# A change to a kernel

A Trainium2 kernel in raw Bass. Each change is traced through the code before it is run; then its result is given, and at the end why.

## The inputs

From the reference program:

~~~python
D_MODEL = 1024
BATCH = 1
SEQ = 256
DEPTH = 1
HEAD_DIM = 64
N_DIFF_HEADS = D_MODEL // 256
DIFF_WIDTH = N_DIFF_HEADS * 2 * HEAD_DIM
N_NAT_HEADS = D_MODEL // 128
NAT_WIDTH = N_NAT_HEADS * HEAD_DIM
MIX_WIDTH = DIFF_WIDTH + NAT_WIDTH
GRID_W = 64
NAT_KH_MAX = 8
NAT_KW = 16
Q_BLOCK = 128
N_EXPERTS = 32
TOP_K = 4
D_FF_EXPERT = D_MODEL
SWIGLU_LIMIT = 7.0
SWIGLU_ALPHA = 1.702
MOE_BLOCK = 128
RMS_EPS = 1e-6
DEPTH_2 = 2
N_ATT_HEADS = 8
ATT_WIDTH = N_ATT_HEADS * HEAD_DIM
N_CONV_GROUPS = 8
CONV_WIDTH = 512
MIX_WIDTH_2 = ATT_WIDTH + CONV_WIDTH
IN_COLS = 4 * ATT_WIDTH + 4 * CONV_WIDTH
CONV_K = 3
DILATED_CONFIGS = ((128, 1), (512, 4), (2048, 16))
NUM_BUCKETS = 32
MAX_DISTANCE = 1024
EPS = 1e-6
NEG = -1e30
FORCE_SCORE = 1e4
SB_HEADS = 8
SB_W = SB_HEADS * HEAD_DIM
NSA_HEADS = 8
NSA_GROUPS = 2
NSA_HPG = NSA_HEADS // NSA_GROUPS
NSA_W = NSA_HEADS * HEAD_DIM
NSA_KV_W = NSA_GROUPS * HEAD_DIM
CMP_LEN = 32
CMP_STRIDE = 16
SEL_BLOCK = 64
SEL_TOPN = 4
def setup_inputs(seed=0):
    out = dict(first_inputs(seed))
    for name, value in second_inputs(seed + 1).items():
        if name != "x":
            out[name + "_2"] = value
    for name, value in third_inputs(seed + 2).items():
        if name != "x":
            out[name + "_3"] = value
    return out
def setup_inputs(seed=0):
    import zlib
    import numpy as np
    out = dict(_drawn_inputs(seed))
    spreads = {}
    factors = {'g_pre_mix': 3.369,
     'g_post_mix': 2.96,
     'lam_k1': 4.096,
     'lam_q2': 4.107,
     'g_subln': 2.759,
     'nat_rpb': 4.662,
     'g_post_ffn': 7.256,
     'b_router': 3.089,
     'b1': 8.0,
     'b2': 8.0,
     'post_norm_g_2': 2.689,
     'norm_mix_3': 8.0,
     'norm_ffn_3': 64.0,
     'nsa_cmp_pe_3': 40.928,
     'hgrn_norm_3': 23.129,
     'norm_final_3': 7.753}
    for name, (base, spread) in spreads.items():
        noise = np.random.default_rng([zlib.crc32(name.encode()), seed]).standard_normal(out[name].shape)
        drawn = base * np.exp(spread * noise) if base else spread * noise
        out[name] = jnp.asarray(drawn.astype(out[name].dtype))
    for name, factor in factors.items():
        out[name] = (out[name] * factor).astype(out[name].dtype)
    return out
~~~

## The kernel

This version passes the check below. Parts that the changes do not touch are left out, as marked.

~~~python
from contextlib import ExitStack
import numpy as np
import concourse.bass as bass
from concourse import mybir
F32 = mybir.dt.float32
U32 = mybir.dt.uint32
ALU = mybir.AluOpType
ACT = mybir.ActivationFunctionType
AX = mybir.AxisListType.X
ADD, SUB, MUL, MAX, MIN = ALU.add, ALU.subtract, ALU.mult, ALU.max, ALU.min
D = 1024
EPS = 1e-6
NEG = -1e30
NE = 32
CAP = 64
class Queue:
    def __init__(self, sem, chained):
        self.sem, self.n, self.prog, self.seen, self.chained, self.vals = sem, 0, [], {}, chained, {}
    def last(self):
        return (self.sem, self.n)
    def wait(self, *toks):
        for sem, val in toks:
            if val > self.seen.get(sem.name, 0):
                self.seen[sem.name] = val
                self.prog.append(lambda e, s=sem, v=val: e.wait_ge(s, v))
    def op(self, fn, *toks, sig=True, chain=None):
        if self.chained if chain is None else chain:
            self.wait(self.last())
        self.wait(*toks)
        if not sig:
            self.prog.append(fn)
            return None
        self.n += 1
        self.prog.append(lambda e, f=fn: f(e).then_inc(self.sem, 1))
        return (self.sem, self.n)
    def load_value(self, key, ap, *toks):
        self.wait(*toks)
# ... lines 38 to 57 left out
class Loads:
    def __init__(self, q, sems):
        self.q, self.sems, self.n = q, sems, 0
    def start(self, out, in_, *toks):
        sem = self.sems[self.n % len(self.sems)]
        val = 16 * (self.n // len(self.sems))
        self.n += 1
        self.q.wait(*toks, (sem, val))
        self.q.prog.append(lambda e: e.dma_start(out, in_).then_inc(sem, 16))
        return (sem, val + 16)
class Ring:
    def __init__(self, bufs):
        self.bufs, self.idle = list(bufs), [(j, ()) for j in range(len(bufs))]
    def take(self):
        assert self.idle, "every buffer is in use"
        j, readers = self.idle.pop(0)
        return j, self.bufs[j], readers
    def free(self, j, *toks):
        self.idle.append((j, toks))
    def add(self, buf, *toks):
        self.bufs.append(buf)
        self.idle.insert(0, (len(self.bufs) - 1, toks))
    def drop(self, n):
        keep = len(self.bufs) - n
        assert len(self.idle) == len(self.bufs)
        self.gone = [t for j, toks in self.idle if j >= keep for t in toks]
        self.idle = [x for x in self.idle if x[0] < keep]
        self.bufs = self.bufs[:keep]
# ... lines 86 to 97 left out
def finish(steps):
    for _ in steps:
        pass
def constants():
# ... lines 102 to 105 left out
    parts = {}
# ... lines 107 to 109 left out
    cs = np.clip(c - 8, 0, 48)
    inside = (c[None, :] >= cs[:, None]) & (c[None, :] < cs[:, None] + 16)
    parts["nat"] = np.tile(np.where(inside, 0.0, NEG), (2, 4))
# ... lines 113 to 127 left out
    parts["slots"] = np.tile(np.arange(64.0), (128, 2))
    parts["iota16"] = np.tile(np.arange(16.0), (128, 1))
    parts["iota128"] = np.tile(np.arange(128.0), (128, 1))
# ... lines 131 to 134 left out
    return np.ascontiguousarray(np.concatenate(list(parts.values()), axis=1).astype(np.float32)), at
def bucket_index():
    rel = np.arange(-255, 256)
# ... lines 138 to 209 left out
def program(nc, ins, con_at, out):
    ctx = ExitStack()
    with ctx:
# ... lines 213 to 216 left out
        T = Queue(sem("s_pe"), False)
        V = Queue(sem("s_dve"), True)
        A = Queue(sem("s_act"), True)
        G = Queue(sem("s_pool"), True)
        S = Queue(sem("s_sp"), False)
        ld = Loads(S, [sem(f"s_ld{i}") for i in range(16)])
        X_ = sb("X", 2048)
        H_ = sb("H", 2048)
        HT_ = sb("HT", 2048)
# ... lines 226 to 229 left out
        ar = sb("ar", AR)
        X = X_[:, :].rearrange("p (q d) -> p q d", q=2)
        H = H_[:, :].rearrange("p (q d) -> p q d", q=2)
        HT = HT_[:, :].rearrange("p (k t) -> p k t", k=8)
        banks = Ring([ctx.enter_context(nc.psum_tensor(f"ps{i}", [128, 512], F32)) for i in range(8)])
        wr = Ring([wbuf[:, i * 4096:(i + 1) * 4096] for i in range(4)])
# ... lines 236 to 241 left out
        def col(n=1):
            used[0] += n
            assert used[0] <= 1024
            return sc[:, used[0] - n:used[0]]
        def arena(start, sizes):
            out_, o = [], start
            for n in sizes:
                out_.append(ar[:, o:o + n])
                o += n
            assert o <= AR, o
            return out_
        def fence():
            toks = [q.last() for q in (T, V, A, G)]
            for q in (T, V, A, G):
                q.wait(*toks)
            return toks
        def tt(q, o, a, b, op, *w):
            return q.op(lambda e: e.tensor_tensor(o, a, b, op), *w)
        def ts(q, o, a, s1, s2, op0, op1, *w):
            if op1 is None:
                return q.op(lambda e: e.tensor_scalar(o, a, s1, None, op0), *w)
            return q.op(lambda e: e.tensor_scalar(o, a, s1, s2, op0, op1), *w)
        def stt(o, a, s, b, op0, op1, *w):
            return V.op(lambda e: e.scalar_tensor_tensor(out=o, in0=a, scalar=s, in1=b, op0=op0, op1=op1), *w)
        def act(o, a, f, *w, scale=1.0, bias=0.0, accum=None):
            if accum is not None:
                return A.op(lambda e: e.activation(o, a, f, bias=bias, scale=scale, accum_out=accum), *w)
            return A.op(lambda e: e.activation(o, a, f, bias=bias, scale=scale), *w)
        def copy(q, o, a, *w):
            if q is A:
                return A.op(lambda e: e.activation(o, a, ACT.Copy), *w)
            return q.op(lambda e: e.tensor_copy(o, a), *w)
        def recip(o, a, *w):
            return V.op(lambda e: e.reciprocal(o, a), *w)
        def reduce(o, a, op, *w):
            return V.op(lambda e: e.tensor_reduce(o, a, AX, op), *w)
        def fill(q, o, v, *w):
            return q.op(lambda e: e.memset(o, v), *w)
        def mm(o, l, r, *w, start=True, stop=True, sig=False):
            return T.op(lambda e: e.matmul(o, l, r, start=start, stop=stop), *w, sig=sig)
        def tr(o, a, *w, sig=False):
            n = a.shape[0]
            return T.op(lambda e: e.transpose(o, a, ident[0:n, 0:n]), *w, sig=sig)
        def load_w(src, n=4096):
            j, buf, rel = wr.take()
            return j, buf[:, 0:n], ld.start(buf[:, 0:n], src, *rel)
        def row(name, a=0, b=None):
            r = ins[name][0:1, a:b if b is not None else ins[name].shape[1]]
            return bass.AP(r.tensor, r.offset, [[0, 128], [1, r.shape[1]]])
        def rows_steps(chunks, lhs, sink, *w, width=512, nk=8):
            for c, src in enumerate(chunks):
                j, buf, tok = load_w(src, nk * width)
# ... lines 294 to 303 left out
        def cols_steps(src, rhs, sink, *w):
            j, buf, tok = load_w(src)
# ... lines 306 to 327 left out
        def transposed(src, dst, *w, nk=8):
            for q in range(2):
                for k0 in range(0, nk, 4):
                    b, ps, rel = banks.take()
                    for k in range(k0, k0 + 4):
                        t = tr(ps[:, (k - k0) * 128:(k - k0 + 1) * 128], src[:, q, k * 128:k * 128 + 128], *rel, *w,
                               sig=(k == k0 + 3))
                    banks.free(b, copy(A, dst[:, k0:k0 + 4, q * 128:q * 128 + 128],
                                       ps[:, :].rearrange("p (k t) -> p k t", k=4), t))
            return A.last()
        def rstd_of(src, tmp, *w):
            s, m, r, o = col(2), col(2), col(2), col(2)
            for q in range(2):
                act(tmp, src[:, q, :], ACT.Square, *w, accum=s[:, q:q + 1])
            t = ts(V, m, s, 1.0 / D, EPS, MUL, ADD, A.last())
            t = act(r, m, ACT.Sqrt, t)
            recip(o, r, t)
            return o
        def normed(r, gain, shift, *w):
            for q in range(2):
                t = stt(H[:, q, :], X[:, q, :], r[:, q:q + 1], gain, MUL, MUL, *w)
                if shift is not None:
                    t = tt(V, H[:, q, :], H[:, q, :], shift, ADD)
            return transposed(H, HT, t)
        def add_normed(tmp, gain, *w):
            r = rstd_of(H, tmp, *w)
            for q in range(2):
                stt(H[:, q, :], H[:, q, :], r[:, q:q + 1], gain, MUL, MUL)
                tt(V, X[:, q, :], X[:, q, :], H[:, q, :], ADD)
            return V.last()
        def to_H(c, q, ps, t):
            return copy(A, H[:, q, c * 512:c * 512 + 512], ps[:, :], t)
        def sigmoid_of(o, a, *w):
            return act(o, a, ACT.Sigmoid, *w)
        t_con = ld.start(con[:, :], ins["con"])
        t_x = ld.start(X_[:, :], ins["x"])
        cc, cs = col(16), col(16)
        t_c = ld.start(cc, ins["ccol"])
        for q in (T, V, A, G):
            q.wait(t_con, t_x)
        t = act(cs, cc, ACT.Sigmoid, t_c)
# ... lines 369 to 375 stand in the diff
                b, ps, rel = banks.take()
                for k in range(8):
                    tp = mm(ps[:, :], CB[:, k, :], wv[:, k, :], tok, t, *rel, start=(k == 0), stop=(k == 7), sig=(k == 7))
                wr.free(j, tp)
                o = MOD[:, c * 512:c * 512 + 512]
                banks.free(b, tt(V, o, o, ps[:, :], ADD, tp, tb))
                yield
        def softmax(s, n, r, *w, gate=None):
            m, z = col(2), col(2)
            reduce(m, s, MAX, *w)
            t = ts(V, m, m, -0.125, None, MUL, None)
            yield
            for q in range(2):
                t2 = act(s[:, q, :], s[:, q, :], ACT.Exp, t, scale=0.125, bias=m[:, q:q + 1], accum=z[:, q:q + 1])
            yield
            recip(r, z, t2)
        def turned(s, pt_ring, t, n=256):
            b, ps, rel = banks.take()
            for kt in range(2):
                for q in range(2):
                    tp = tr(ps[:, kt * 256 + q * 128:kt * 256 + q * 128 + 128], s[:, q, kt * 128:kt * 128 + 128],
                            t, *rel, sig=(kt == 1 and q == 1))
            j, pt, prel = pt_ring.take()
            tc = copy(A, pt, ps[:, :], tp, *prel)
            banks.free(b, tc)
            return j, pt, tc, tp
        def scores(qT, kT, head, *w, khead=None):
            kh = head if khead is None else khead
            o = 64 * (head % 2)
            b, ps, rel = banks.take()
            for q in range(2):
                t = mm(ps[:, q * 256:q * 256 + 256], qT[o:o + 64, (head // 2) * 256 + q * 128:(head // 2) * 256 + q * 128 + 128],
                       kT[o:o + 64, (kh // 2) * 256:(kh // 2) * 256 + 256], *rel, *w, sig=(q == 1))
            return b, ps[:, :].rearrange("p (q k) -> p q k", q=2), t
        def attention_one():
            MOD, dq, dk, nq, nk, dv, nv, MIXf, O, SS, PP, CBf, GA = arena(0, [6144] + [1024] * 6 + [2048, 1024, 5 * 512, 3 * 512,
                                                                                   1024, 4096])
            CB = CBf.rearrange("p (k n) -> p k n", k=8)
            t_g = ld.start(GA, row("gains"))
            finish(modulation([ins["ada"][c] for c in range(6)], MOD[:, 0:3072], CB, 0, row("b_ada", 0, 3072)))
            sh1, sc1, gt1, sh2, sc2, gt2 = (MOD[:, i * D:i * D + D] for i in range(6))
            stt(sc1, sc1, 1.0, GA[:, 0:D], ADD, MUL, t_g)
            tt(V, gt1, gt1, GA[:, D:2 * D], MUL)
            MIX = MIXf.rearrange("p (k t) -> p k t", k=8)
            r = rstd_of(X, H[:, 0, :])
            t = normed(r, sc1, sh1, V.last(), A.last())
            cols_of(ins["win"][0], HT, cols_to(dq), t)
            cols_of(ins["win"][1], HT, cols_to(dk))
            def rows_to(dst, n=512):
                return lambda c, q, ps, t: copy(A, dst[:, q * n:q * n + n], ps[:, 0:n], t)
            rows_of([ins["win"][2]], HT, rows_to(dv))
            def more_projections():
                yield from cols_steps(ins["win"][3], HT, cols_to(nq))
                yield from cols_steps(ins["win"][4], HT, cols_to(nk))
                yield from rows_steps([ins["win"][5]], HT, rows_to(nv))
            def more_modulation():
                yield from modulation([ins["ada"][c] for c in range(6, 12)], MOD[:, 3072:6144], CB, 0, row("b_ada", 3072, 6144))
                stt(sc2, sc2, 1.0, GA[:, 2 * D:3 * D], ADD, MUL)
                tt(V, gt2, gt2, GA[:, 3 * D:4 * D], MUL)
            t_qkv = A.last()
            lv, gs = O[:, 0:256], H[:, 0, 0:128]
            t_l = ld.start(lv, row("lam"), *[q.last() for q in (T, V, A, G)])
            t_gs = ld.start(gs, row("gsub"))
            ls, lam = col(2), col(1)
            lp = H[:, 0, 128:256].rearrange("p (m d) -> p m d", m=2)
            lw = lv.rearrange("p (m c d) -> p m c d", m=2, c=2)
            tt(V, lp, lw[:, :, 0, :], lw[:, :, 1, :], MUL, t_l)
            t = reduce(ls, lp, ADD)
            t = act(ls, ls, ACT.Exp, t)
            tt(V, lam, ls[:, 0:1], ls[:, 1:2], SUB, t)
            ts(V, lam, lam, 0.2, None, ADD, None)
            ts(V, gs, gs, 0.8, None, MUL, None, t_gs)
            S2 = Ring([SS[:, i * 512:i * 512 + 512] for i in range(5)])
            P2 = Ring([PP[:, i * 512:i * 512 + 512] for i in range(3)])
            O4 = O.rearrange("p (q h e) -> p q h e", q=2, h=4)
            def diff(h):
                maps = []
                for m in range(2):
# ... lines 454 to 458 left out
                    maps.append((j, s, col(2)))
                    yield
                for j, s, r in maps:
                    yield from softmax(s, 256, r)
                s0, s1, r0, r1 = maps[0][1], maps[1][1], maps[0][2], maps[1][2]
                for q in range(2):
                    ts(V, s1[:, q, :], s1[:, q, :], r1[:, q:q + 1], lam, MUL, MUL)
# ... lines 466 to 523 left out
        def route(MOD):
            sh2, sc2 = MOD[:, 3 * D:4 * D], MOD[:, 4 * D:5 * D]
            WR, BR, GT, LG, RP, EX = arena(6144, [256, 32, 64, 64, 64, 64])
            t_w = ld.start(WR, ins["wr"], *[q.last() for q in (T, V, A, G)])
# ... lines 528 to 532 left out
            for q in range(2):
                for k in range(8):
                    t2 = mm(ps[:, q * 32:q * 32 + 32], HT[:, k, q * 128:q * 128 + 128], wv[:, k, :], t, t_w, *rel,
# ... lines 536 to 541 left out
            top, nm, z = col(16), col(2), col(2)
            ti, tf = col(16).bitcast(U32), col(16)
# ... lines 544 to 562 left out
        def experts(MOD, gates, chosen):
            gt2 = MOD[:, 5 * D:6 * D]
            ALLQ = (T, V, A, G)
# ... lines 566 to 571 left out
            now = [q.last() for q in ALLQ]
# ... lines 573 to 609 left out
            for q in ALLQ:
                q.wait(*more[0][2], *more[1][2], t_b1, t_pl)
# ... lines 612 to 634 left out
            def up(e, x, bg, bl, tm_r, xe_r, eb):
                jx, xe, tx = x
                bufs = []
                for gl, bk in ((0, bg), (1, bl)):
# ... lines 639 to 649 left out
                    if gl == 0:
# ... lines 651 to 654 left out
                        t_s = act(s, g, ACT.Sigmoid, tg, scale=1.702)
# ... lines 656 to 660 left out
            def turn(a, bk, at_r, tm_r):
# ... lines 662 to 666 left out
                ja, at, rel = at_r.take()
# ... lines 668 to 670 left out
            def down(e, a, bk, y_r, at_r):
                ja, at, ta = a
# ... lines 673 to 730 left out
            for e in range(NE + 1):
                if e < NE:
                    for q in ALLQ:
                        q.load_value(e, cnt[0:1, e:e + 1])
                    W[e] = [load_w(ins["w1"][4 * e + c]) for c in range(2)]
                    W[e] += [load_w(ins["w1"][4 * e + c]) for c in range(2, 4)]
# ... lines 737 to 739 left out
                    ebs.free(je, T.last())
                    for j, _, _ in W[e]:
                        wr.free(j, T.last())
# ... lines 743 to 745 left out
                    W[e] += [load_w(ins["w2"][2 * e + c]) for c in range(2)]
# ... lines 747 to 749 left out
                    break
                if prev is not None:
                    scatter(prev[0], 0, prev[1], (banks, banks), sgs, sts, ys)
                second_half_more(e)
                for j, _, _ in W[e][4:]:
                    wr.free(j, T.last())
                prev = (e, y)
# ... lines 757 to 780 stand in the diff
            cols_of(w[1], HT, cols_to(k_))
            rows_of([w[2]], HT, lambda c, q, ps, t: copy(A, v_[:, q * 512:q * 512 + 512], ps[:, :], t))
            t_qkv = A.last()
            jn, BNb, t_nb = load_w(ins["relb"])
            BN = BNb.rearrange("p (h q k) -> p h q k", h=8, q=2)
            S2 = Ring([SS[:, i * 512:i * 512 + 512] for i in range(4)])
            P2 = Ring([PP[:, i * 512:i * 512 + 512] for i in range(3)])
            cw = CW.rearrange("p (l k m) -> p l k m", l=2, k=3)
            uz = u.rearrange("p (m t) -> p m t", m=4)
            def gates_and_convolution():
                yield from cols_steps(w[4], HT, cols_to(u))
                yield from cols_steps(w[6], HT, cols_to(cg))
                t_z = tt(G, u, u, cg, MUL, A.last())
                yield from cols_steps(w[5], HT, cols_to(bg))
                yield from cols_steps(w[7], HT, cols_to(gc))
                cv = H[:, 1, :].rearrange("p (m t) -> p m t", m=4)
                for m in range(4):
                    w0, w1, w2 = (cw[:, n, k, m:m + 1] for k in range(3))
                    ts(V, cv[:, m, :], uz[:, m, :], w1, None, MUL, None, t_z, t_cw)
                    stt(cv[:, m, 1:256], uz[:, m, 0:255], w0, cv[:, m, 1:256], MUL, ADD)
                    stt(cv[:, m, 0:255], uz[:, m, 1:256], w2, cv[:, m, 0:255], MUL, ADD)
                t_cv = V.last()
                yield from cols_steps(w[3], HT, cols_to(ga))
                sg, sa = cg, H[:, 0, :]
                t_sg = act(sg, gc, ACT.Sigmoid, t_z)
                t_sa = act(sa, ga, ACT.Sigmoid)
                tt(G, gc, gc, sg, MUL, t_sg)
# ... lines 808 to 813 stand in the diff
                s = s.rearrange("p (q k) -> p q k", q=2)
                banks.free(b, stt(s, BN[:, h, :, :], 8.0, ps, MUL, ADD, t, t_nb, *rel))
                tt(V, s, s, C("dil").rearrange("p (q k) -> p q k", q=2), ADD)
                yield
                r = col(2)
                yield from softmax(s, 256, r)
                for q in range(2):
                    t = ts(V, s[:, q, :], s[:, q, :], r[:, q:q + 1], None, MUL, None)
# ... lines 822 to 826 left out
                for kt in range(2):
                    t = mm(ps[:, 0:256], v_[:, kt * 512 + (h // 2) * 128:kt * 512 + (h // 2) * 128 + 128],
                           pt[:, kt * 256:kt * 256 + 256], tc, *rel, start=(kt == 0), stop=(kt == 1), sig=(kt == 1))
                P2.free(jp, t)
                o = 64 * (h % 2)
                banks.free(b, copy(V, MIX[o:o + 64, h // 2, :], ps[o:o + 64, 0:256], t))
            interleave([dilated(h) for h in range(8)], 3, gates_and_convolution())
# ... lines 834 to 847 stand in the diff
            P2 = Ring([PP[:, i * 512:i * 512 + 512] for i in range(4)])
            def region(off, sizes):
                o, res = off, []
                for n in sizes:
                    res.append(R[:, o:o + n])
                    o += n
                assert o <= 9 * 1024
                return res
            def rows_to(dst, n=512, lo=0, hi=512):
                return lambda c, q, ps, t: copy(A, dst[:, q * n:q * n + n], ps[:, lo:hi], t)
            sq, sk, sv, ON, SX, nq, kv, vr = region(0, [1024, 1024, 1024, 256, 3 * 1024, 1024, 1024, 560])
            def next_projections():
                yield from cols_steps(W[3], HT, cols_to(nq))
                yield from cols_steps(W[4], HT, cols_to(kv))
                yield from rows_steps([ins["kvr3"]], HT, rows_to(vr, 280, 0, 280), width=280)
            cols_of(W[0], HT, cols_to(sq), t_h)
            cols_of(W[1], HT, cols_to(sk))
            rows_of([W[2]], HT, rows_to(sv))
            t_sb = A.last()
            fill(V, ON, 1.0)
            SB = Ring([SX[:, i * 1024:i * 1024 + 1024] for i in range(3)])
            before = C("before").rearrange("p (q k) -> p q k", q=2)
            def stick(h):
# ... lines 871 to 875 left out
                banks.free(b, ts(V, s, ps, 0.125, None, MUL, None, t, *rel, *xrel))
                t = stt(L, s, -1.0, s, MUL, MIN)
                yield
                act(L, L, ACT.Exp, t)
                yield
                t = act(L, L, ACT.Ln, bias=1.0)
# ... lines 882 to 911 left out
            now = [q.last() for q in (T, V, A, G)]
# ... lines 913 to 930 left out
            for g in range(2):
                o = 64 * g
                T.wait(T.last())
                for j in range(32):
                    t2 = mm(ps[0:64, g * 16:g * 16 + 15], wc[o:o + 64, 0, j, :], xp[o:o + 64, 0, :, j], t, t_wc, *rel,
# ... lines 936 to 940 left out
            for g in range(2):
                o = 64 * g
                T.wait(T.last())
                for j in range(32):
                    t2 = mm(ps[0:15, g * 64:g * 64 + 64], xp[o:o + 64, 1, :, j], wc[o:o + 64, 1, j, :], t, *rel,
# ... lines 946 to 952 left out
            def nsa(g, p):
# ... lines 954 to 960 left out
                jc, c, crel = cz.take()
# ... lines 962 to 1010 left out
            A.wait(t_kc)
# ... lines 1012 to 1015 left out
            now = [q.last() for q in (T, V, A, G)]
# ... lines 1017 to 1042 left out
            for h in range(4):
                q_, k_, f_ = (a[:, h * 256:h * 256 + 256] for a in (qh, kh, fh))
                fill(V, SF, 1.0, T.last())
                for grp in range(2):
                    j, buf, rel = hb.take()
# ... lines 1048 to 1063 left out
                    for s in range(2):
# ... lines 1065 to 1068 left out
                        pv = ps[:, :].rearrange("p (l t) -> p l t", l=4)
# ... lines 1070 to 1084 left out
                iv = [ih[:, s * 512 + h * 128:s * 512 + h * 128 + 128] for s in range(2)]
                mm(ps[:, 0:128], at[:, 0, 0:128], iv[0], t, t_i, *rel)
                mm(ps[:, 128:256], at[:, 0, 128:256], iv[0], start=True, stop=False)
                t = mm(ps[:, 128:256], at[:, 1, 0:128], iv[1], start=False, stop=True, sig=True)
                ov = OH.rearrange("p (q h e) -> p q h e", q=2, h=4)
                banks.free(b, copy(V, ov[:, :, h, :], ps[:, 0:256].rearrange("p (q e) -> p q e", q=2), t))
            finish(merge_gates)
            sqv, so = KQ[:, 0:1024].rearrange("p (g e) -> p g e", g=8), col(8)
            Og = OH.rearrange("p (g e) -> p g e", g=8)
            t_hn = ld.start(SS[:, 0:512], row("gains3", 3 * D, 3 * D + 512), T.last(), V.last())
            tt(V, sqv, Og, Og, MUL, T.last())
            reduce(so, sqv, ADD)
            t = ts(V, so, so, 1.0 / 128, EPS, MUL, ADD)
            t = act(so, so, ACT.Sqrt, t)
            recip(so, so, t)
# ... lines 1100 to 1110 left out
            fence()
            for n in range(3):
                def merge(c, q, ps, t, n=n):
                    o, g = H[:, q, c * 512:c * 512 + 512], gm[:, q, n, c * 512:c * 512 + 512]
                    if n == 0:
                        return tt(V, o, ps[:, :], g, MUL, t)
                    t = tt(V, g, ps[:, :], g, MUL, t)
                    tt(V, o, o, g, ADD)
                    return t
                rows_of([ins["wbr3"][2 * n + c] for c in range(2)], OT[:, n, :, :], merge, t_ot, V.last(), nk=4)
            transposed(H, HT, V.last())
            def residual(c, q, ps, t):
                o = X[:, q, c * 512:c * 512 + 512]
                return tt(V, o, o, ps[:, :], ADD, t)
# ... lines 1125 to 1136 stand in the diff
            QT = QTf.rearrange("p (m t) -> p m t", m=8)
# ... lines 1138 to 1270 stand in the diff
        S.wait(t_o)
        @block.sync
        def _(e):
            S.run(e)
        @block.gpsimd
        def _(e):
            G.run(e)
        @block.scalar
        def _(e):
            A.run(e)
        @block.tensor
        def _(e):
            T.run(e)
        @block.vector
        def _(e):
            V.run(e)
def kernel(**inputs):
    import concourse.bacc as bacc
    from concourse.bass_utils import run_bass_kernel_spmd
# ... lines 1290 to 1292 left out
    ins = {k: nc.dram_tensor(k + "_in", v.shape, F32, kind="ExternalInput").ap() for k, v in arrays.items()}
    out = nc.dram_tensor("out", (128, 2 * D), F32, kind="ExternalOutput").ap()
    program(nc, ins, con_at, out)
    r = run_bass_kernel_spmd(nc, [{k + "_in": v for k, v in arrays.items()}], core_ids=[0])
    return r.results[0]["out"].reshape(128, 2, D).transpose(1, 0, 2).reshape(1, 256, D)
~~~

## The check

Each version is built for the chip and then run in the instruction-level simulator with its race detector on. The run must end, and the outputs must be finite and agree with the reference within bounds. A version can fail by a data race, a semaphore race, a deadlock, NaN or inf, wrong values, a read of memory that it has not written, or a refusal by the build. The simulator fills memory that was never written with NaN and refuses most reads of bytes that still belong to an earlier tile.

## Change 1, to the kernel above

~~~diff
--- before.py
+++ after.py
@@ -369,7 +369,7 @@
         t_cs = tt(V, cs, cs, cc, MUL, t)
         def modulation(chunks, MOD, CB, c0, bias, *w):
             tb = ld.start(MOD, bias, *w)
-            t = copy(V, CB, cs[:, c0:c0 + 8].rearrange("p (k o) -> p k o", o=1).to_broadcast([128, 8, 128]), t_cs, *w)
+            t = copy(G, CB, cs[:, c0:c0 + 8].rearrange("p (k o) -> p k o", o=1).to_broadcast([128, 8, 128]), t_cs, *w)
             for c, src in enumerate(chunks):
                 j, buf, tok = load_w(src)
                 wv = buf.rearrange("p (k n) -> p k n", k=8)
@@ -757,24 +757,28 @@
             for i in range(2):
                 banks.free(more[i][0], V.last(), A.last(), T.last())
             wr.drop(2)
-            fence()
+            toks = fence()
             copy(V, H_[:, :], ACf)
             add_normed(TMf[:, 0:1024], gt2, V.last())
-            fence()
-        def layer_two(n):
-            MOD, GA, CBf = arena(0, [3072, 2048, 1024])
-            CB = CBf.rearrange("p (k n) -> p k n", k=8)
-            now = [q.last() for q in (T, V, A, G)]
-            t_g = ld.start(GA, row("gains2", 2048 * n, 2048 * n + 2048), *now)
-            finish(modulation([ins["ada2"][6 * n + c] for c in range(6)], MOD, CB, 8, row("b_ada2", 3072 * n, 3072 * n + 3072), *now))
-            sh, scl, gt = (MOD[:, i * D:i * D + D] for i in range(3))
+            return toks
+        def modulation_two(n, toks):
+            MOD, = arena(20072 - 3072 if n else 0, [3072])
+            GA, CBf = arena(20072, [2048, 1024])
+            t_g = ld.start(GA, row("gains2", 2048 * n, 2048 * n + 2048), *toks)
+            yield from modulation([ins["ada2"][6 * n + c] for c in range(6)], MOD, CBf.rearrange("p (k n) -> p k n", k=8), 8,
+                                  row("b_ada2", 3072 * n, 3072 * n + 3072), *toks)
+            scl, gt = MOD[:, D:2 * D], MOD[:, 2 * D:3 * D]
             stt(scl, scl, 1.0, GA[:, 0:D], ADD, MUL, t_g)
             tt(V, gt, gt, GA[:, D:2 * D], MUL)
-            fence()
+        def layer_two(n, toks):
+            MOD, = arena(20072 - 3072 if n else 0, [3072])
+            sh, scl, gt = (MOD[:, i * D:i * D + D] for i in range(3))
+            r = rstd_of(X, H[:, 0, :], V.last())
+            if n == 0:
+                finish(modulation_two(0, toks))
             q_, k_, v_, ga, u, bg, cg, gc, MIXf, SS, PP, CW = arena(3072, [1024] * 8 + [2048, 4 * 512, 3 * 512, 24])
             MIX = MIXf.rearrange("p (k t) -> p k t", k=8)
-            t_cw = ld.start(CW, ins["conv"], V.last(), G.last())
-            r = rstd_of(X, H[:, 0, :])
+            t_cw = ld.start(CW, ins["conv"], V.last(), G.last(), *toks)
             t = normed(r, scl, sh, A.last())
             w = [ins["win2"][8 * n + c] for c in range(8)]
             cols_of(w[0], HT, cols_to(q_), t)
@@ -808,6 +812,8 @@
                 tt(G, gc, gc, bg, MUL)
                 tt(G, MIX[:, 4:8, :], cv, gc.rearrange("p (m t) -> p m t", m=4), MUL, t_cv)
                 tt(G, ga, ga, sa, MUL, t_sa)
+                if n == 0:
+                    yield from modulation_two(1, [q.last() for q in (T, V, A, G)])
             def dilated(h):
                 b, ps, t = scores(q_, k_, h, t_qkv)
                 j, s, rel = S2.take()
@@ -834,14 +840,14 @@
             wr.free(jn, V.last())
             tt(V, MIX[:, 0:4, :], MIX[:, 0:4, :], ga.rearrange("p (m t) -> p m t", m=4), MUL, G.last())
             rows_of([ins["wout2"][2 * n + c] for c in range(2)], MIX, to_H, V.last(), G.last())
+            toks = fence()
             add_normed(SS[:, 0:1024], gt, A.last())
-            fence()
-        def mixer_three():
+            return toks
+        def mixer_three(toks):
             OTf, GM, G3, SS, PP, R = arena(0, [3 * 1024, 6144, 1024, 4 * 512, 4 * 512, 9 * 1024])
             OT = OTf.rearrange("p (b m t) -> p b m t", b=3, m=4)
-            now = [q.last() for q in (T, V, A, G)]
-            t_g = ld.start(G3, row("gains3", 0, D), *now)
-            r = rstd_of(X, H[:, 0, :])
+            r = rstd_of(X, H[:, 0, :], V.last())
+            t_g = ld.start(G3, row("gains3", 0, D), *toks)
             t_h = normed(r, G3, None, t_g, A.last())
             W = [ins["win3"][c] for c in range(15)]
             S2 = Ring([SS[:, i * 512:i * 512 + 512] for i in range(4)])
@@ -1125,12 +1131,12 @@
             rows_of([ins["wout3"][c] for c in range(2)], HT, residual, A.last())
             fence()
         def peer():
-            NJ = 64
-            GTf, SK, G3, QTf, KE, TI = arena(0, [NJ * 256, 2048, 1024, 2048, 128, 3 * 256])
-            RT, = arena(16384 + 2048 + 1024 + 2048 + 128 + 768, [2176])
+            NJ = 32
+            BUFf, SK, QTf, W1, W2, KE, TI = arena(0, [2 * NJ * 256, 2048, 2048, 1800, 256, 128, 3 * 256])
+            G3 = QTf[:, 0:1024]
             now = [q.last() for q in (T, V, A, G)]
             t_g = ld.start(G3, row("gains3", D, 2 * D), *now)
-            t_k = ld.start(KE, ins["keys"])
+            t_k = ld.start(KE, ins["keys"], *now)
             r = rstd_of(X, H[:, 0, :])
             normed(r, G3, None, t_g, A.last())
             fence()
@@ -1138,133 +1144,169 @@
             for c in range(2):
                 cols_of(ins["wq3"][c], HT, cols_to(QTf[:, c * 1024:c * 1024 + 1024]), A.last())
             t_q = A.last()
-            Hf = H_[:, :]
-            W1, W2, W3 = GTf[:, 0:2048], GTf[:, 2048:4096], GTf[:, 4096:6144]
+            W3 = H_[:, :]
             TI3 = TI.rearrange("p (n t) -> p n t", n=3)
             iota16 = C("iota16")
-            for q in range(2):
-                sv = SK.rearrange("p (h a k) -> p h a k", h=8, a=2)
-                for a in range(2):
-                    for h0 in (0, 4):
+            accs = [banks.take() for _ in range(4)]
+            first_rel = [r for a in accs for r in a[2]]
+            buf = [BUFf[:, i * NJ * 256:(i + 1) * NJ * 256] for i in range(2)]
+            read = [[], []]
+            filled = {}
+            def best_keys():
+                for q in range(2):
+                    sv = SK.rearrange("p (h a k) -> p h a k", h=8, a=2)
+                    for a in range(2):
+                        for h0 in (0, 4):
+                            b, ps, rel = banks.take()
+                            for hh in range(4):
+                                t = mm(ps[:, hh * 128:hh * 128 + 128], QT[64 * a:64 * a + 64, h0 + hh, q * 128:q * 128 + 128],
+                                       KE[64 * a:64 * a + 64, :], t_q, t_k, *rel, sig=(hh == 3))
+                            banks.free(b, copy(A, sv[:, h0:h0 + 4, a, :], ps[:, :].rearrange("p (h k) -> p h k", h=4), t, V.last()))
+                    t_s = A.last()
+                    top = W1[:, 0:256].rearrange("p (h a k) -> p h a k", h=8, a=2)
+                    ti = W1[:, 256:512].bitcast(U32).rearrange("p (h a k) -> p h a k", h=8, a=2)
+                    tf = W1[:, 512:768].rearrange("p (h a k) -> p h a k", h=8, a=2)
+                    cand = W2.rearrange("p (i j) -> p i j", i=16)
+                    best = W1[:, 768:896].rearrange("p (h k) -> p h k", h=8)
+                    pos = W1[:, 896:1024].bitcast(U32).rearrange("p (h k) -> p h k", h=8)
+                    ph = W1[:, 1024:1152]
+                    pl = W1[:, 1152:1280]
+                    def top16(vals, idx, src):
+                        V.op(lambda e: e.max(vals[:, 0:8], src), t_s)
+                        V.op(lambda e: e.max_index(idx[:, 0:8], vals[:, 0:8], src))
+                        V.op(lambda e: e.match_replace(src, vals[:, 0:8], src, -3e38))
+                        V.op(lambda e: e.max(vals[:, 8:16], src))
+                        V.op(lambda e: e.max_index(idx[:, 8:16], vals[:, 8:16], src))
+                    for h in range(8):
+                        for a in range(2):
+                            top16(top[:, h, a, :], ti[:, h, a, :], sv[:, h, a, :])
+                        if h % 2:
+                            yield
+                    copy(V, tf, ti)
+                    for h in range(8):
+                        t0 = top[:, h, 0, :].rearrange("p (k o) -> p k o", o=1).to_broadcast([128, 16, 16])
+                        t1 = top[:, h, 1, :].rearrange("p (o k) -> p o k", o=1).to_broadcast([128, 16, 16])
+                        tt(V, cand, t0, t1, ADD)
+                        top16(best[:, h, :], pos[:, h, :], W2)
+                        if h % 2:
+                            yield
+                    U = W1[:, 896:1024].bitcast(U32)
+                    pu = W1[:, 1280:1408].bitcast(U32)
+                    ts(V, pu, U, 4, None, ALU.logical_shift_right, None)
+                    copy(V, ph, pu)
+                    ts(V, pu, U, 15, None, ALU.bitwise_and, None)
+                    copy(V, pl, pu)
+                    res = W1[:, 1408:1792].rearrange("p (n s) -> p n s", n=3)
+                    for n, px in enumerate((ph, pl)):
+                        pv = px.rearrange("p (s o) -> p s o", o=1).to_broadcast([128, 128, 16])
+                        iv = iota16.rearrange("p (o r) -> p o r", o=1).to_broadcast([128, 128, 16])
+                        eq = W3.rearrange("p (s r) -> p s r", r=16)
+                        tt(V, eq, pv, iv, ALU.is_equal)
+                        for h in range(8):
+                            tv = tf[:, h, n, :].rearrange("p (o r) -> p o r", o=1).to_broadcast([128, 16, 16])
+                            eh = eq[:, h * 16:h * 16 + 16, :]
+                            tt(V, eh, eh, tv, MUL)
+                        reduce(res[:, n, :], eq, ADD)
+                        yield
+                    gt, gz, gm_ = res[:, 2, :].rearrange("p (h k) -> p h k", h=8), col(8), W1[:, 1792:1800]
+                    ts(V, gm_, best[:, :, 0:1].rearrange("p h k -> p (h k)"), -1.0, None, MUL, None)
+                    for h in range(8):
+                        t = act(gt[:, h, :], best[:, h, :], ACT.Exp, V.last(), bias=gm_[:, h:h + 1], accum=gz[:, h:h + 1])
+                    recip(gz, gz, t)
+                    tt(V, gt, gt, gz.rearrange("p (h o) -> p h o", o=1).to_broadcast([128, 8, 16]), MUL)
+                    b, ps, rel = banks.take()
+                    for n in range(3):
+                        t = tr(ps[:, n * 128:n * 128 + 128], res[:, n, :], V.last(), *rel, sig=(n == 2))
+                    t = copy(V, TI3[:, :, q * 128:q * 128 + 128], ps[:, 0:384].rearrange("p (n t) -> p n t", n=3), t)
+                    banks.free(b, t)
+            def hidden(part):
+                o = buf[part % 2].rearrange("p (j t) -> p j t", j=NJ)
+                for jc in range(part * NJ // 4, (part + 1) * NJ // 4):
+                    ju, wu, tu = load_w(ins["u"][jc])
+                    uv = wu.rearrange("p (j k i) -> p j k i", j=4, k=8)
+                    for jj in range(0, 4, 2):
                         b, ps, rel = banks.take()
-                        for hh in range(4):
-                            t = mm(ps[:, hh * 128:hh * 128 + 128], QT[64 * a:64 * a + 64, h0 + hh, q * 128:q * 128 + 128],
-                                   KE[64 * a:64 * a + 64, :], t_q, t_k, *rel, sig=(hh == 3))
-                        banks.free(b, copy(A, sv[:, h0:h0 + 4, a, :], ps[:, :].rearrange("p (h k) -> p h k", h=4), t, V.last()))
-                t_s = A.last()
-                top = W1[:, 0:256].rearrange("p (h a k) -> p h a k", h=8, a=2)
-                ti = W1[:, 256:512].bitcast(U32).rearrange("p (h a k) -> p h a k", h=8, a=2)
-                tf = W1[:, 512:768].rearrange("p (h a k) -> p h a k", h=8, a=2)
-                cand = W2.rearrange("p (h i j) -> p h i j", h=8, i=16)
-                best = W1[:, 768:896].rearrange("p (h k) -> p h k", h=8)
-                pos = W1[:, 896:1024].bitcast(U32).rearrange("p (h k) -> p h k", h=8)
-                ph = W1[:, 1024:1152]
-                pl = W1[:, 1152:1280]
-                def top16(vals, idx, src):
-                    V.op(lambda e: e.max(vals[:, 0:8], src), t_s)
-                    V.op(lambda e: e.max_index(idx[:, 0:8], vals[:, 0:8], src))
-                    V.op(lambda e: e.match_replace(src, vals[:, 0:8], src, -3e38))
-                    V.op(lambda e: e.max(vals[:, 8:16], src))
-                    V.op(lambda e: e.max_index(idx[:, 8:16], vals[:, 8:16], src))
-                for h in range(8):
-                    for a in range(2):
-                        top16(top[:, h, a, :], ti[:, h, a, :], sv[:, h, a, :])
-                copy(V, tf, ti)
-                for h in range(8):
-                    t0 = top[:, h, 0, :].rearrange("p (k o) -> p k o", o=1).to_broadcast([128, 16, 16])
-                    t1 = top[:, h, 1, :].rearrange("p (o k) -> p o k", o=1).to_broadcast([128, 16, 16])
-                    tt(V, cand[:, h, :, :], t0, t1, ADD)
-                    top16(best[:, h, :], pos[:, h, :], W2[:, h * 256:h * 256 + 256])
-                U = W1[:, 896:1024].bitcast(U32)
-                pu = W1[:, 1280:1408].bitcast(U32)
-                ts(V, pu, U, 4, None, ALU.logical_shift_right, None)
-                copy(V, ph, pu)
-                ts(V, pu, U, 15, None, ALU.bitwise_and, None)
-                copy(V, pl, pu)
-                res = W1[:, 1408:1792].rearrange("p (n s) -> p n s", n=3)
-                for n, px in enumerate((ph, pl)):
-                    pv = px.rearrange("p (s o) -> p s o", o=1).to_broadcast([128, 128, 16])
-                    iv = iota16.rearrange("p (o r) -> p o r", o=1).to_broadcast([128, 128, 16])
-                    eq = W3.rearrange("p (s r) -> p s r", r=16)
-                    tt(V, eq, pv, iv, ALU.is_equal)
-                    for h in range(8):
-                        tv = tf[:, h, n, :].rearrange("p (o r) -> p o r", o=1).to_broadcast([128, 16, 16])
-                        eh = eq[:, h * 16:h * 16 + 16, :]
-                        tt(V, eh, eh, tv, MUL)
-                    reduce(res[:, n, :], eq, ADD)
-                gt, gz, gm_ = res[:, 2, :].rearrange("p (h k) -> p h k", h=8), col(8), W1[:, 1792:1800]
-                ts(V, gm_, best[:, :, 0:1].rearrange("p h k -> p (h k)"), -1.0, None, MUL, None)
-                for h in range(8):
-                    t = act(gt[:, h, :], best[:, h, :], ACT.Exp, V.last(), bias=gm_[:, h:h + 1], accum=gz[:, h:h + 1])
-                recip(gz, gz, t)
-                tt(V, gt, gt, gz.rearrange("p (h o) -> p h o", o=1).to_broadcast([128, 8, 16]), MUL)
-                b, ps, rel = banks.take()
-                for n in range(3):
-                    t = tr(ps[:, n * 128:n * 128 + 128], res[:, n, :], V.last(), *rel, sig=(n == 2))
-                t = copy(V, TI3[:, :, q * 128:q * 128 + 128], ps[:, 0:384].rearrange("p (n t) -> p n t", n=3), t)
-                banks.free(b, t)
-            fence()
-            GT = GTf.rearrange("p (j t) -> p t j", j=NJ)
-            GJ = GTf.rearrange("p (j t) -> p j t", j=NJ)
+                        for n in range(2):
+                            for k in range(8):
+                                t = mm(ps[:, n * 256:n * 256 + 256], uv[:, jj + n, k, :], HT[:, k, :], tu, *rel,
+                                       start=(k == 0), stop=(k == 7), sig=(k == 7))
+                        j = jc * 4 + jj - part * NJ
+                        banks.free(b, act(o[:, j:j + 2, :], ps[:, :].rearrange("p (j t) -> p j t", j=2), ACT.Gelu, t,
+                                          *read[part % 2]))
+                        yield
+                    wr.free(ju, T.last())
+                filled[part] = A.last()
             i128 = C("iota128")
-            oi = Ring([RT[:, i * 128:i * 128 + 128] for i in range(4)])
-            oj = Ring([RT[:, 512 + i * 128:512 + i * 128 + NJ] for i in range(4)])
-            ab = Ring([RT[:, 1024 + i * 256:1024 + i * 256 + 256] for i in range(4)])
-            accs = [banks.take() for _ in range(4)]
-            small = Ring([x[1] for x in [banks.take() for _ in range(4)]])
-            first_rel = [r for a in accs for r in a[2]]
-            for part in range(128 // NJ):
-                for t0 in range(0, 256, 8):
-                    b, ps, rel = small.take()
-                    for t_ in range(t0, t0 + 8):
+            oi = Ring([SK[:, i * 128:i * 128 + 128] for i in range(8)])
+            oj = Ring([SK[:, 1024 + i * NJ:1024 + i * NJ + NJ] for i in range(8)])
+            def weigh(part):
+                g = buf[part % 2].rearrange("p (j t) -> p t j", j=NJ)
+                for t0 in range(0, 256, 16):
+                    b, ps, rel = banks.take()
+                    for t_ in range(t0, t0 + 16):
                         ji, oib, irel = oi.take()
                         jj, ojb, jrel = oj.take()
-                        t1 = ts(V, oib, i128, TI3[:, 0, t_:t_ + 1], TI3[:, 2, t_:t_ + 1], ALU.is_equal, MUL, *irel)
-                        t2 = ts(G, ojb, i128[:, part * NJ:part * NJ + NJ], TI3[:, 1, t_:t_ + 1], None, ALU.is_equal, None, *jrel)
-                        tp = mm(ps[:, (t_ - t0) * NJ:(t_ - t0) * NJ + NJ], oib, ojb, t1, t2, *rel, *first_rel, sig=True)
+                        t1 = ts(V, oib, i128, TI3[:, 0, t_:t_ + 1], TI3[:, 2, t_:t_ + 1], ALU.is_equal, MUL, *irel, *t_best)
+                        t2 = ts(G, ojb, i128[:, part * NJ:part * NJ + NJ], TI3[:, 1, t_:t_ + 1], None, ALU.is_equal, None, *jrel,
+                                *t_best)
+                        tp = mm(ps[:, (t_ - t0) * NJ:(t_ - t0) * NJ + NJ], oib, ojb, t1, t2, *rel, sig=True)
                         oi.free(ji, tp)
                         oj.free(jj, tp)
-                    small.free(b, copy(A, GT[:, t0:t0 + 8, :], ps[:, :].rearrange("p (t j) -> p t j", j=NJ), tp))
-                t_gt = A.last()
+                        if t_ % 8 == 7:
+                            if t_ == t0 + 15:
+                                o = g[:, t0:t0 + 16, :]
+                                banks.free(b, tt(V, o, o, ps[:, :].rearrange("p (t j) -> p t j", j=NJ), MUL, tp, filled[part]))
+                            yield
+            def spread(part, t_w):
+                a = buf[part % 2].rearrange("p (j t) -> p j t", j=NJ)
                 for jc in range(part * NJ // 4, (part + 1) * NJ // 4):
-                    ju, wu, tu = load_w(ins["u"][jc])
                     jv, wv, tv = load_w(ins["v"][jc])
-                    uv = wu.rearrange("p (j k i) -> p j k i", j=4, k=8)
                     vv = wv.rearrange("p (j d) -> p j d", j=4)
-                    ready = []
                     for jj in range(4):
-                        b, ps, rel = small.take()
-                        for k in range(8):
-                            t = mm(ps[:, 0:256], uv[:, jj, k, :], HT[:, k, :], tu, *rel, start=(k == 0), stop=(k == 7), sig=(k == 7))
-                        ja, a, arel = ab.take()
-                        t = act(a, ps[:, 0:256], ACT.Gelu, t, *arel)
-                        small.free(b, t)
-                        t = tt(V, a, a, GJ[:, jc * 4 + jj - part * NJ, :], MUL, t, t_gt)
-                        ready.append((ja, a, t))
-                    wr.free(ju, T.last())
-                    for jj, (ja, a, t) in enumerate(ready):
                         for q in range(2):
                             for c in range(2):
-                                tp = mm(accs[2 * q + c][1][:, :], a[:, q * 128:q * 128 + 128], vv[:, jj, c * 512:c * 512 + 512],
-                                        t, tv, start=(jc == 0 and jj == 0), stop=(jc == 31 and jj == 3), sig=(c == 1 and q == 1))
-                        ab.free(ja, tp)
+                                tp = mm(accs[2 * q + c][1][:, :], a[:, jc * 4 + jj - part * NJ, q * 128:q * 128 + 128],
+                                        vv[:, jj, c * 512:c * 512 + 512], t_w, tv, *first_rel,
+                                        start=(jc == 0 and jj == 0), stop=(jc == 31 and jj == 3), sig=(c == 1 and q == 1))
+                        yield
                     wr.free(jv, tp)
-                fence()
+                read[part % 2] = [tp]
+            parts = 128 // NJ
+            h01 = (step for part in range(2) for step in hidden(part))
+            for _ in best_keys():
+                next(h01, None)
+            V.wait(T.last())
+            G.wait(V.last())
+            t_best = [V.last()]
+            while 0 not in filled:
+                next(h01)
+            for _ in weigh(0):
+                next(h01, None)
+            finish(h01)
+            for part in range(parts):
+                w = weigh(part + 1) if part + 1 < parts else iter(())
+                for _ in spread(part, V.last()):
+                    next(w, None)
+                finish(w)
+                if part + 2 < parts:
+                    finish(hidden(part + 2))
+            tp = T.last()
             for q in range(2):
                 for c in range(2):
                     o = X[:, q, c * 512:c * 512 + 512]
                     tt(V, o, o, accs[2 * q + c][1][:, :], ADD, tp)
             fence()
+            G3 = W1[:, 0:1024]
             t_g = ld.start(G3, row("gains3", 2 * D, 3 * D), *[q.last() for q in (T, V, A, G)])
             r = rstd_of(X, H[:, 0, :])
             for q in range(2):
                 stt(X[:, q, :], X[:, q, :], r[:, q:q + 1], G3, MUL, MUL, t_g)
         MOD = attention_one()
         gates, chosen = route(MOD)
-        experts(MOD, gates, chosen)
-        layer_two(0)
-        layer_two(1)
-        mixer_three()
+        toks = experts(MOD, gates, chosen)
+        toks = layer_two(0, toks)
+        toks = layer_two(1, toks)
+        mixer_three(toks)
         peer()
         ring = [q.last() for q in (T, V, A, G)]
         t_o = ld.start(out, X_[:, :], *ring)
~~~

### Trace

1. Hunks in order.
- `modulation`: the `CB` broadcast copy moves from V to G.
- `experts` tail: the fence tokens are kept, the last fence is dropped and `toks` is returned.
- `modulation_two`: MOD goes to column 0 (n=0) or 17000 (n=1), GA and CB to 20072.
- `layer_two`: `rstd_of` comes first, and n=1's modulation moves into layer 0's filler generator. Its last fence now precedes `add_normed`.
- `mixer_three`: takes `toks`, and the order of the norm and the G3 load changes.
- `peer`: NJ is 32, there are two gelu buffers, four free banks come from `banks`, W3 is `H_`, the generators `best_keys`, `hidden`, `weigh`, `spread` are added, and the rings `oi`, `oj` live in SK.

2. Is the G copy legal? It copies SBUF to SBUF, [128,8,128] with a step-0 source, fp32. GPSIMD may do this. `t_cs` orders V's write of `cs` before it, and `mm(..., tok, t, ...)` orders T after it.

3. Is CB free when it is rewritten in `attention_one`? The first call writes fresh memory. `more_modulation` calls `modulation` with no `*w`, so the G copy waits only for G's own last and for `t_cs`. On V this was safe, because V had waited for `tp` in each `tt(V, o, o, ps[:, :], ADD, tp, tb)`. On G the order against the six chunks' matmuls needs some G op in between that waits on V, A or T. The printed attention lines before it have no G op. The end of the body of `diff` and the place where `more_modulation` starts are in lines 466 to 523, left out. This stays open as a possible WAR race. The values written would be identical, so only a race report could come of it.

4. Arena sums. Layer two: 3072 + 8192 + 2048 + 2048 + 1536 + 24 = 16920, below 17000. MOD of n=1 takes 17000..20072, GA 20072..22120, CB 22120..23144. `attention_one` already forms 24576, so AR is at least that. `peer`: 16384 + 2048 + 2048 + 1800 + 256 + 128 + 768 = 23432 fits.

5. Does `modulation_two(0, toks)` overwrite data still read? `toks` precedes `copy(V, H_[:, :], ACf)` and `add_normed(TMf..., gt2, ...)`. gt2 is 5120..6144, clear of MOD 0..3072 and of GA. The places of ACf and TMf are in left-out lines, so whether they miss 0..3072 and 20072..23144 cannot be read here.

6. Does the removed fence expose q_, k_, v_? v_ is 5120..6144, on top of gt2. A writes it after matmuls that need HT, HT needs the transposes, and those wait for V's `normed` ops. V is chained, so its gt2 reads are complete. The `t_cw` load takes `V.last(), G.last(), *toks`. `rstd_of(X, H[:, 0, :], V.last())` makes A wait for X and H. Closed.

7. `modulation_two(1, [q.last() ...])` runs at the end of the filler. GA and CB were used by n=0: V read GA and T read CB. Both are covered by the four tokens, since the CB group's last matmul signals and matmuls complete in program order, as the Trainium skill's TensorE page states. It takes one bank and one weight slot, and frees both before each yield. `jn` holds one weight slot of four. No ring assertion follows.

8. Layer 1 and the mixer. The layer's fence tokens precede `add_normed`, which touches SS 13312..14336 and gt (2048..3072, or 19048..20072). The mixer's G3 load covers 9216..10240, old cg, last used before the fence. SX covers the old gt, but V writes it, and V is chained. `kv` covers old CB at 22120. A writes it after T tokens later than those matmuls. Closed.

9. `peer` start. G3 aliases QTf[0:1024]. `normed` reads it, then `fence()` stands before `cols_of` writes QTf. KE now waits for `now`. W3 is `H_`: its transposes are finished before that fence, and later only V touches it until the final norm.

10. `best_keys`. For q=1, A overwrites SK with `V.last()` awaited. `top16` waits `t_s`. W2 is now 256 columns, and each head's `cand` is consumed before the next on chained V. `res` is rewritten for q=1 after V's TI3 copy waited for the transposes. `gm_` is rewritten after `recip` waited for A.

11. `hidden`. Part 0 has jc 0..7, and j = 0,2,...,30. Each bank holds two groups of 256 columns, and the second group's start clears bits only after the first is complete, so nothing is lost. Part 3: jc 24..31, j = jc*4+jj-96, 0..30. Gelu reads the bank after the second group's signal.

12. Counts. `best_keys` yields 10 per q, 20 in all. `hidden` yields 16 per part. `filled[0]` is set on the 17th `next`, so the `while` exits at once. `weigh(0)` yields 32 times and `finish(h01)` sets `filled[1]`. Inside the loop, part 0 emits spread(0) with weigh(1), then hidden(2). Part 1 emits weigh(2), where `filled[2]` exists. Part 2 has weigh(3), with `filled[3]` from part 1. Part 3 has an empty iterator.

13. Banks: four accumulators and four others. `weigh` holds one over a yield, while `hidden` takes and frees another. No assertion.

14. SK reuse by the rings: `G.wait(V.last())` and `t_best` put the first `ojb` after V's reads of SK and of A's data. V writes `oib` in its own chain. Ring slots return with `tp`. Each `weigh` bank holds 16 x 32 = 512 columns, single matmuls on disjoint columns.

15. Does the in-place product race? `tt(V, o, o, ps, MUL, tp, filled[part])` follows all gelu writes of that part. `spread(part, V.last())` evaluates the token after the whole `weigh(part)`: for part 0 before the loop, for later parts after `finish(w)`. One operand is in PSUM and one in SBUF, which VectorE permits.

16. Is buffer reuse ordered? hidden(part+2) writes buf[part % 2] with `*read[part % 2]`, set to the final signalled `tp` of `spread(part)`. The generator reads the list when it runs, after the assignment. Accumulators start at jc 0, jj 0 and stop at jc 31, jj 3, one group per bank. `tp = T.last()` is the final matmul's signal. W1[0:1024] for the last gain is loaded after a fence.

17. Weighing. Every printed dependence of the large rewrite closes. Two places rest on unseen lines: G's order against T at the second CB write in `attention_one`, and the location of ACf and TMf. Both would show as a data race. The riskiest new access in print is A's gelu write into a reused buffer, closed by `read[part % 2] = [tp]`. The forecast is a pass, with a data race as the main alternative.

Verdict before the run: it passes the check (chance of passing: 70 in 100).

### Result

The version failed with a data race.

~~~text
RaceCondition: Single-core race (core 0)
READ(ar) without proper synchronization with prior op WRITE(ar) which is Pool instruction #6, but this READ is only synchronized with Pool instructions through #5.
Prior Instruction I-989 :  PL TensorCopy wait:S[s_pool]>=1 out=[dt.float32@ar_set+19456:[[24576, 128], [1, 1024]]] in=[dt.float32@sc_set+16:[[1024, 128], [1, 8], [0, 128]]]  update:S[s_pool]++1
Current Instruction I-10382 :  PE Matmult wait:S[s_pool]>=1 out=[dt.float32@ps0_set:[[512, 128], [1, 512]]] in=[dt.float32@wbuf_set:[[16384, 128], [1, 512]], dt.float32@ar_set+19456:[[24576, 128], [1, 128]]] start_tensor_calc=True stop_tensor_calc=False tile_size=(128, 128) tile_position=(0, 0) 
~~~

## Trying a fix

Step 3 found it. Offset `ar`+19456 is attention's `CB`; I-989, waiting `s_pool`>=1, is G's second copy there. The first modulation's chunk-0 matmul I-10382, also waiting `s_pool`>=1, still reads it. The copy's move to G needs an explicit wait for T's last signal.

~~~diff
--- before.py
+++ after.py
@@ -370,5 +370,5 @@
         def modulation(chunks, MOD, CB, c0, bias, *w):
             tb = ld.start(MOD, bias, *w)
-            t = copy(G, CB, cs[:, c0:c0 + 8].rearrange("p (k o) -> p k o", o=1).to_broadcast([128, 8, 128]), t_cs, *w)
+            t = copy(G, CB, cs[:, c0:c0 + 8].rearrange("p (k o) -> p k o", o=1).to_broadcast([128, 8, 128]), t_cs, T.last(), *w)
             for c, src in enumerate(chunks):
                 j, buf, tok = load_w(src)
~~~

`T.last()` is evaluated when the generator starts, after the first modulation's last signalled matmul, so the second copy follows every read of the old `CB`. T's earlier work waits only for operations already queued, so no cycle forms, and no space or bank count changes. The main risk is a fault hidden so far: the unseen places of `ACf` and `TMf` against the loads under the older `toks`. A pass is more likely. Chance of passing: 77 in 100.

The patched version passed the check.

The pass confirms that a wait for T before the Pool copy removes the race; the patched version was not run on a chip. It cures the fault and keeps the copy on G. In `more_modulation`, `T.last()` is the latest T signal when the generator starts, so the copy may also wait for matmuls issued after the last one that reads `CB`. The same wait in the other calls was not tested alone.

## Why change 1 failed

The rule is in the code: `Queue.op` orders an op only by its own queue and the tokens given. In the kernel above the copy was on V, which had waited for `tp` in each `tt(V, o, o, ps[:, :], ADD, tp, tb)`.

Both copies write the same fp32 bytes from unchanged `cs[:, 0:8]`, so a chip would very likely compute the same values (not run). The Trainium skill's architecture page calls unsynchronised access a hazard in general.

The trace in hindsight. Step 3 reached the exact pair, then left it: "This stays open as a possible WAR race". Step 17 weighed it below a pass, although nothing printed put a G op that waits on T's first six chunks in between. The printed code argued the other way. `modulation([ins["ada"][c] for c in range(6, 12)], MOD[:, 3072:6144], CB, 0, row("b_ada", 3072, 6144))` gives no token, the printed lines of `attention_one` put nothing else on G, and the `t_l` load, which takes all four queues' tokens, makes S wait and not G. The move from V to G had removed the only printed protection, so the race should have led the forecast.

Step 3 was right that the values are identical and only a race report follows. Step 5's doubt, about ACf and TMf, stayed open too. The patched version keeps those regions and `toks`, so its pass shows no race there in the simulator. The arena sums of step 4 and the yield counts of step 12 hold. Step 12 is wrong that `finish(h01)` sets `filled[1]`: `h01` yields 32 times, `best_keys` takes 20 of them, and the 13th `next(h01, None)` in the loop over `weigh(0)` runs it to its end and sets `filled[1]`. `finish(h01)` then finds nothing left, and the order of the work is no less safe.

To carry over. When a write to a reused buffer moves to another queue, list the waits the old queue had already made on that buffer's readers, and find for each reader an order before the write on the new queue, by a direct wait or through another queue's token. A call without tokens on a queue with no other work has none, even if the rewritten bytes are the same.
